# A change to a kernel

A Trainium2 kernel in Tile. Each change is traced through the code before it is run; then its result is given, and at the end why.

## The inputs

From the reference program:

~~~python
D_MODEL = 2048
BATCH = 1
SEQ = 256
DEPTH = 1
CTX_LEN = 256
GRID_W = 64
Q_BLOCK = 128
ROPE_THETA = 10000.0
EPS = 1e-6
ADA_CHUNKS = 6
A_HEADS = 16
A_KV_HEADS = 4
A_HEAD_DIM = 128
B_HEADS = 8
B_HEAD_DIM = 64
B_V_DIM = 2 * B_HEAD_DIM
A_Q = A_HEADS * A_HEAD_DIM
A_KV = A_KV_HEADS * A_HEAD_DIM
B_QK = B_HEADS * 2 * B_HEAD_DIM
B_V = B_HEADS * B_V_DIM
KV_WIDTH = 2 * A_KV + B_QK + B_V
IN_WIDTH = KV_WIDTH + A_Q + B_QK + 2 * D_MODEL
D_FF = -(-8 * D_MODEL // (3 * 256)) * 256
kernel_name = "hybrid_gqa_diffattn_prefix_dit_block"
_drawn_inputs = setup_inputs
def setup_inputs(seed: int = 0) -> dict:
    key = jax.random.key(seed)
    ks = jax.random.split(key, 24)
    f32 = jnp.float32
    L = DEPTH
    def w(k, shape, fan_in, s=1.0):
        return jax.random.normal(k, shape, f32) * (s * fan_in ** -0.5)
    def gain(k, shape):
        return 1.0 + 0.05 * jax.random.normal(k, shape, f32)
    return {
        'x': jax.random.normal(ks[0], (BATCH, SEQ, D_MODEL), f32),
        'c': jax.random.normal(ks[1], (BATCH, D_MODEL), f32),
        'ctx': jax.random.normal(ks[2], (BATCH, CTX_LEN, D_MODEL), f32),
        'c_ctx': jax.random.normal(ks[3], (D_MODEL,), f32),
        'w_ada': w(ks[4], (L, D_MODEL, ADA_CHUNKS * D_MODEL), D_MODEL, 0.5),
        'b_ada': 0.02 * jax.random.normal(ks[5], (L, ADA_CHUNKS * D_MODEL), f32),
        'norm1_g': gain(ks[6], (L, D_MODEL)),
        'w_in': w(ks[7], (L, D_MODEL, IN_WIDTH), D_MODEL),
        'q_norm_a': gain(ks[8], (L, A_HEAD_DIM)),
        'k_norm_a': gain(ks[9], (L, A_HEAD_DIM)),
        'q_norm_b': gain(ks[10], (L, B_HEAD_DIM)),
        'k_norm_b': gain(ks[11], (L, B_HEAD_DIM)),
        'lam_q1': 0.1 * jax.random.normal(ks[12], (L, B_HEAD_DIM), f32),
        'lam_k1': 0.1 * jax.random.normal(ks[13], (L, B_HEAD_DIM), f32),
        'lam_q2': 0.1 * jax.random.normal(ks[14], (L, B_HEAD_DIM), f32),
        'lam_k2': 0.1 * jax.random.normal(ks[15], (L, B_HEAD_DIM), f32),
        'subln_g': gain(ks[16], (L, B_V_DIM)),
        'w_br_a': w(ks[17], (L, A_Q, D_MODEL), A_Q),
        'w_br_b': w(ks[18], (L, B_V, D_MODEL), B_V),
        'w_out': w(ks[19], (L, D_MODEL, D_MODEL), D_MODEL),
        'norm2_g': gain(ks[20], (L, D_MODEL)),
        'w_ff_gate': w(ks[21], (L, D_MODEL, D_FF), D_MODEL),
        'w_ff_up': w(ks[22], (L, D_MODEL, D_FF), D_MODEL),
        'w_ff_down': w(ks[23], (L, D_FF, D_MODEL), D_FF),
    }
def setup_inputs(seed=0):
    import zlib
    import numpy as np
    out = dict(_drawn_inputs(seed))
    spreads = {}
    factors = {'norm1_g': 8.0,
     'q_norm_a': 8.0,
     'k_norm_a': 8.0,
     'q_norm_b': 8.0,
     'k_norm_b': 8.0,
     'lam_q1': 8.0,
     'lam_k1': 4.166,
     'lam_q2': 64.0,
     'lam_k2': 8.0,
     'subln_g': 7.505,
     'norm2_g': 3.681}
    for name, (base, spread) in spreads.items():
        noise = np.random.default_rng([zlib.crc32(name.encode()), seed]).standard_normal(out[name].shape)
        drawn = base * np.exp(spread * noise) if base else spread * noise
        out[name] = __import__('jax').numpy.asarray(drawn.astype(out[name].dtype))
    for name, factor in factors.items():
        out[name] = (out[name] * factor).astype(out[name].dtype)
    return out
~~~

## The kernel

This version passes the check below. Parts that the changes do not touch are left out, as marked.

~~~python
import math
from contextlib import ExitStack, nullcontext
import numpy as np
import concourse.bass as bass
import concourse.tile as tile
from concourse import mybir
from concourse._compat import with_exitstack
from concourse.masks import make_identity
F32 = mybir.dt.float32
F32R = mybir.dt.float32r
AF = mybir.ActivationFunctionType
ALU = mybir.AluOpType
AX = mybir.AxisListType
P = 128
D = 2048
NKT = D // P
SEQ = 256
CTX = 256
GRID_W = 64
ROPE_THETA = 10000.0
EPS = 1e-6
AH, AKV, AD = 16, 4, 128
BH, BD, BV = 8, 64, 128
KVW = 3072
# ... lines 25 to 28 left out
DFF = 5632
LAM_INIT = 0.8 - 0.6 * math.exp(-0.3 * 0)
CG = 512
WK = 2
WRAW = 7
BIG = 15
WHI = 3
WLO = 3
TURN = 3
TURN2 = 5
STEPS = ((0, 1), (1, 1), (2, 2), (4, 4), (8, 4), (12, 4))
@with_exitstack
def hybrid_block(ctx: ExitStack, tc: tile.TileContext, t: dict, out: bass.AP):
    nc = tc.nc
    big = ctx.enter_context(tc.tile_pool(name="big", bufs=BIG))
    wp = ctx.enter_context(tc.tile_pool(name="wp", bufs=3))
    tab = ctx.enter_context(tc.tile_pool(name="tab", bufs=1))
    scr = ctx.enter_context(tc.tile_pool(name="scr", bufs=2))
    sm = ctx.enter_context(tc.tile_pool(name="sm", bufs=4))
    dram = ctx.enter_context(tc.tile_pool(name="dram", bufs=1, space=bass.MemoryType.DRAM))
    psum = ctx.enter_context(tc.tile_pool(name="psum", bufs=2, space=bass.MemoryType.PSUM))
    def big_tile(name, dt=F32):
        return big.tile([P, 2048], dt, tag="big", name=name)
    def mm_ps(name="mm"):
        return psum.tile([P, CG], F32, tag="mm", bufs=4, name=name)
    def tp_ps(name="tp"):
        return psum.tile([P, CG], F32, tag="tp", bufs=2, name=name)
    def s_ps(name="s"):
        return psum.tile([P, CG], F32, tag="s", bufs=2, name=name)
    def scratch(name, n=CG, dt=F32, tag="scr", bufs=3):
        return scr.tile([P, n], dt, tag=tag, bufs=bufs, name=name)
    def small(name, n):
        return sm.tile([P, n], F32, tag=f"sm{n}", name=name)
    ident = tab.tile([P, P], F32, name="ident")
    make_identity(nc, ident)
    neghalf = tab.tile([P, 8], F32, name="neghalf")
    nc.gpsimd.memset(neghalf, -0.5)
    ones = tab.tile([P, 32], F32, name="ones")
    nc.gpsimd.memset(ones, 1.0)
    cst = scratch("cst", CG, tag="sq", bufs=2).rearrange("p (k m) -> p k m", m=32)
    nc.gpsimd.memset(cst, 0.0)
    head = scratch("head", P)[0:80, :]
    nc.sync.dma_start(out=head, in_=t["head"])
    warm = small("warm", 1)
    nc.scalar.activation(out=warm, in_=neghalf[:, 0:1], func=AF.Silu)
    sums = tab.tile([P, 24], F32, name="sums")
    ssq, r_tok = sums[:, 0:16].rearrange("p (i q) -> p i q", i=4), sums[:, 20:24]
    nc.gpsimd.memset(sums, EPS)
    tok_in = {}
    def load_tokens(src, i):
        tok_in[i] = big_tile(f"tok{i}")
        for h in range(2):
            nc.sync.dma_start(out=tok_in[i][:, h * 2 * CG:(h + 1) * 2 * CG],
                              in_=src[0, i % 2 * P:(i % 2 + 1) * P, h * 2 * CG:(h + 1) * 2 * CG])
    load_tokens(t["x"], 2)
    nc.scalar.activation(out=head[0:32, :], in_=head[0:32, :], func=AF.Silu)
    hps = tp_ps("hps")
    nc.tensor.transpose(out=hps[:, 0:80], in_=head, identity=ident[0:80, 0:80])
    nc.vector.tensor_copy(out=cst[:, :, 0:2], in_=hps[:, 0:32].rearrange("p (w k) -> p k w", w=2))
    vt = tab.tile([P, 80], F32, name="vt")
    nc.vector.tensor_copy(out=vt, in_=hps[:, 0:80])
    sc = vt[:, 0:32].rearrange("p (w k) -> p w k", w=2)
    bada = vt[:, 32:64]
    g1 = vt[:, 64:80]
    last_pow = []
    def rstd_of(ss, n, dim, name, by=1.0):
        r = small(name, n)
        nc.vector.tensor_scalar(out=r, in0=ss, scalar1=by / dim, scalar2=EPS * by, op0=ALU.mult, op1=ALU.add)
        last_pow.append(nc.gpsimd.tensor_tensor(out=r, in0=r, in1=neghalf[:, 0:n], op=ALU.pow))
        return r
    def squares_act(i, c0=CG, c1=3 * CG, late=None):
        mid = tok_in[i][:, c0:c1]
        with tc.issue_after(late.ins) if late else nullcontext():
            nc.scalar.activation(out=mid, in_=mid, func=AF.Square, scale=D ** -0.5, accum_out=ssq[:, i, 0:1])
    def squares_dve(i, parts=(0, 3), late=None):
        with tc.issue_after(late.ins) if late else nullcontext():
            for n, q in enumerate(parts):
                src = tok_in[i][:, q * CG:(q + 1) * CG]
                dst = src if q else scratch("junk", tag="p", bufs=4)
                held = nc.vector.scalar_tensor_tensor(out=dst, in0=src, scalar=1.0 / D, in1=src, op0=ALU.mult, op1=ALU.mult,
                                                      accum_out=ssq[:, i, 1 + n:2 + n])
        return held
    def row_norm(i):
        r = r_tok[:, i:i + 1]
        nc.vector.tensor_reduce(out=r, in_=ssq[:, i, :], axis=AX.X, op=ALU.add)
        last_pow.append(nc.gpsimd.tensor_tensor(out=r, in0=r, in1=neghalf[:, 0:1], op=ALU.pow))
        xt = tok_in[i][:, 0:P]
        nc.vector.tensor_scalar(out=xt, in0=xt, scalar1=r, scalar2=None, op0=ALU.mult)
    r_of = []
    def spread_rstd():
        r_all = big_tile("r_all")[:, 0:4 * P].rearrange("p (i c) -> p i c", i=4)
        r_of.append(r_all)
        diag = scratch("diag")
        nc.vector.tensor_tensor(out=diag.rearrange("p (i c) -> p i c", i=4), in0=ident.unsqueeze(1).to_broadcast([P, 4, P]),
                                in1=r_tok.unsqueeze(2).to_broadcast([P, 4, P]), op=ALU.mult)
        ps = tp_ps("r_all")
        for g in range(4):
            nc.tensor.matmul(ps[32 * g:32 * g + 32, :], lhsT=ones, rhs=diag, start=True, stop=True)
        nc.scalar.copy(out=r_all, in_=ps.rearrange("p (i c) -> p i c", i=4))
    tok_t = {}
    def load_turned(q):
        tok_t[q] = big_tile(f"tok_t{q}").rearrange("p (i k c) -> p i k c", i=4, c=P)
        k0 = 1 if q == 0 else 0
        for i, nm in ((2, "x_t"), (0, "ctx_t")):
            nc.sync.dma_start(out=tok_t[q][:, i:i + 2, k0:], in_=t[nm][q].rearrange("p i (k c) -> p i k c", c=P)[:, :, k0:])
    def small_loads():
        kept = tab.tile([P, BV + AD + BD], F32, name="kept")
        nc.sync.dma_start(out=kept, in_=t["kept"].partition_broadcast(P).rearrange("p l d -> p (l d)"))
        used = scratch("used", 4 * BD + AD + BD, tag="p", bufs=4)
        nc.sync.dma_start(out=used, in_=t["used"].partition_broadcast(P).rearrange("p l d -> p (l d)"))
        turns_in = scratch("cs", 2 * AD + 2 * BD, tag="p", bufs=4)
        nc.sync.dma_start(out=turns_in, in_=t["rope"])
        lamv = used[:, 0:4 * BD].rearrange("p (i c) -> p i c", i=4)
        gains = {"ka": kept[:, BV:BV + AD], "kb": kept[:, BV + AD:], "qa": used[:, 4 * BD:4 * BD + AD], "qb": used[:, 4 * BD + AD:]}
        cosin = {"a": turns_in[:, 0:2 * AD].rearrange("p (i w c) -> p i w c", i=2, w=2),
                 "b": turns_in[:, 2 * AD:].rearrange("p (i w c) -> p i w c", i=2, w=2)}
        return lamv, kept[:, 0:BV], gains, cosin
    rope = {}
    neglam = sums[:, 8:9]
    def tables():
        for br, hd in (("a", AD), ("b", BD)):
            half = hd // 2
            for qk in ("q", "k"):
                g, tb = gains[qk + br], tab.tile([P, 2, 2, hd], F32, name=f"rp_{qk}{br}")
                for i in range(2):
                    for w in range(2):
                        for h in range(2):
                            nc.gpsimd.tensor_tensor(out=tb[:, i, w, h * half:(h + 1) * half], in0=cosin[br][:, i, w, :],
                                                    in1=g[:, h * half:(h + 1) * half], op=ALU.mult)
                rope[qk + br] = tb
    def lambdas():
        nc.vector.tensor_scalar(out=gsub, in0=gsub, scalar1=1.0 - LAM_INIT, scalar2=None, op0=ALU.mult)
        nc.vector.tensor_tensor(out=lamv[:, 0:2, :], in0=lamv[:, 0:2, :], in1=lamv[:, 2:4, :], op=ALU.mult)
        lam = small("lam", 2)
        nc.vector.tensor_reduce(out=lam, in_=lamv[:, 0:2, :], axis=AX.X, op=ALU.add)
        nc.scalar.activation(out=lam, in_=lam, func=AF.Exp)
        nc.vector.tensor_tensor(out=neglam, in0=lam[:, 1:2], in1=lam[:, 0:1], op=ALU.subtract)
        nc.vector.tensor_scalar(out=neglam, in0=neglam, scalar1=-LAM_INIT, scalar2=None, op0=ALU.add)
    last_hi, last_lo = [], []
    def load_raw(r0, c0, n=2):
        raw = wp.tile([P, WK, CG], F32, tag="wraw", bufs=WRAW, name="wraw")
        nc.sync.dma_start(out=raw[:, 0:n], in_=w_in[r0:r0 + P, c0:c0 + n * CG].rearrange("p (k c) -> p k c", c=CG))
        return raw
    def load_pair(r0, c0):
        return split_w(load_raw(r0, c0), WK)
    def load_w(src, r0, c0, nk=WK, in_big=False):
        raw = wp.tile([P, WK, CG], F32, tag="wraw", bufs=WRAW, name="wraw")
        nc.sync.dma_start(out=raw[:, 0:nk], in_=src[r0:r0 + nk * P, c0:c0 + CG].rearrange("(k p) c -> p k c", p=P))
        return split_w(raw, nk, in_big)
    def split_w(raw, nk, in_big=False, late=None):
        if in_big:
            both = big_tile("wbig", F32R).rearrange("p (h k c) -> p h k c", h=2, c=CG)
            hi, lo = both[:, 0], both[:, 1]
        else:
            hi = wp.tile([P, WK, CG], F32R, tag="whi", bufs=WHI, name="whi")
            lo = wp.tile([P, WK, CG], F32R, tag="wlo", bufs=WLO, name="wlo")
        with tc.issue_after(late[0].ins) if late else nullcontext():
            last_hi.append(nc.scalar.copy(out=hi[:, 0:nk], in_=raw[:, 0:nk]))
        with tc.issue_after(late[1].ins) if late else nullcontext():
            last_lo.append(nc.vector.tensor_tensor(out=lo[:, 0:nk], in0=raw[:, 0:nk], in1=hi[:, 0:nk].bitcast(F32), op=ALU.subtract))
        return hi, lo
    def mm3(ps, ah, al, wh, wl, first, last, skip=False):
        nc.tensor.matmul(ps, lhsT=ah, rhs=wh, start=first, stop=False, skip_group_check=skip)
        nc.tensor.matmul(ps, lhsT=ah, rhs=wl, start=False, stop=False, skip_group_check=skip)
        return nc.tensor.matmul(ps, lhsT=al, rhs=wh, start=False, stop=last, skip_group_check=skip)
    def split(hi, lo, src):
        nc.scalar.copy(out=hi, in_=src)
        return nc.vector.tensor_tensor(out=lo, in0=src, in1=hi.bitcast(F32), op=ALU.subtract)
    class Parts:
        def __init__(self, name, nkt):
            self.name, self.nkt, self.tiles = name, nkt, {}
        def tile4(self, g):
            if g not in self.tiles:
                self.tiles[g] = big_tile(f"{self.name}{g}", F32R).rearrange("p (h k c) -> p h k c", h=2, c=SEQ)
            return self.tiles[g]
        def at(self, kt, c0=0, n=SEQ):
            v = self.tile4(kt // 4)
            return v[:, 0, kt % 4, c0:c0 + n], v[:, 1, kt % 4, c0:c0 + n]
        def four(self, g, c0=0, n=SEQ):
            v = self.tile4(g)
            return v[:, 0, :, c0:c0 + n], v[:, 1, :, c0:c0 + n]
    w_in = t["w_in"][0]
    w_ada = t["w_ada"][0]
    xT = Parts("xT", NKT)
    acc = {}
    for nm, n in (("ka", 1), ("va", 1), ("kb", 2), ("vb", 2)):
        acc[nm] = [big_tile(f"{nm}{i}") for i in range(n)]
    kv_of = [("ka", 0), ("va", 0), ("kb", 0), ("kb", 1), ("vb", 0), ("vb", 1)]
    def ada_cond(k0, nk):
        ncol = nk * P
        kk = 2 * CG // ncol
        n0 = k0 * P * 2 * D // (P * 2 * CG)
        mod = []
        for part in range(2):
            aps = s_ps("ada")
            held = []
            for q in range(0, NKT, kk):
                wt = wp.tile([P, 2 * CG], F32, tag="wraw", bufs=WRAW, name="wada").rearrange("p (k c) -> p k c", c=ncol)
                nc.sync.dma_start(out=wt, in_=t["ada_t"][n0].rearrange("p (k c) -> p k c", c=ncol))
                n0 += 1
                held += [(q + j, wt[:, j, :]) for j in range(kk)]
                last = q + kk == NKT
                if len(held) < 4 * kk and not last:
                    continue
                for k, rhs in held:
                    g = k % 4
                    last_pe[0] = nc.tensor.matmul(aps[32 * g:32 * g + 32, 0:ncol], lhsT=cst[:, k, :], rhs=rhs, start=(k < 4), stop=(k >= NKT - 4))
                held = []
                if last:
                    asb = scratch("asb")
                    last_asb.append(nc.scalar.copy(out=asb[:, 0:ncol], in_=aps[:, 0:ncol]))
                yield None
                if last:
                    atp = tp_ps("atp")
                    for j in range(nk):
                        nc.tensor.transpose(out=atp[:, j * P:(j + 1) * P], in_=asb[:, j * P:(j + 1) * P], identity=ident)
                    m = small(f"mod{part}", 8)
                    mv = m[:, 0:2 * nk].rearrange("p (j w) -> p j w", w=2)
                    nc.vector.tensor_reduce(
                        out=mv, in_=atp[:, 0:ncol].rearrange("p (j g m) -> p j m g", g=4, m=32)[:, :, 0:2, :],
                        axis=AX.X, op=ALU.add)
                    nc.vector.tensor_tensor(out=mv, in0=mv,
                                            in1=bada[:, part * NKT + k0: part * NKT + k0 + nk].unsqueeze(2).to_broadcast([P, nk, 2]), op=ALU.add)
                    mod.append(mv)
        shift, scale = mod
        nc.vector.scalar_tensor_tensor(out=scale, in0=scale, scalar=1.0,
                                       in1=g1[:, k0:k0 + nk].unsqueeze(2).to_broadcast([P, nk, 2]), op0=ALU.add, op1=ALU.mult)
        cond_of[k0] = (shift, scale)
    last_pe, last_asb = [None], []
    cond_of = {}
    cT_of = {}
    def modulated(k0, nk):
        shift, scale = cond_of[k0]
        cT = big_tile("cT", F32R).rearrange("p (h k c) -> p h k c", h=2, c=CTX)
        cT_of[k0] = cT
        for w in range(2):
            for j in range(0, nk, 2):
                hx = scratch("hx")
                m = min(2, nk - j)
                kt, i0 = k0 + j, 2 - 2 * w
                v, k = (xT.tile4(kt // 4), kt % 4) if w == 0 else (cT, j)
                for jj in range(m):
                    z = hx[:, jj * SEQ:(jj + 1) * SEQ]
                    s_c, b_c = scale[:, j + jj, w:w + 1], shift[:, j + jj, w:w + 1]
                    nc.vector.scalar_tensor_tensor(out=z.rearrange("p (i c) -> p i c", i=2), in0=tok_t[kt // 4][:, i0:i0 + 2, kt % 4 + jj, :],
                                                   scalar=s_c, in1=r_of[0][:, i0:i0 + 2, :], op0=ALU.mult, op1=ALU.mult)
                    hi, lo = [v[:, x, k + jj, :] for x in range(2)]
                    nc.scalar.activation(out=hi, in_=z, func=AF.Identity, bias=b_c)
                    nc.vector.scalar_tensor_tensor(out=lo, in0=z, scalar=b_c, in1=hi.bitcast(F32), op0=ALU.add, op1=ALU.subtract)
                yield None
    firsts, last_first, first_hi = {}, [], []
    def keep_busy(n):
        idle = mm_ps("idle")
        with tc.issue_after(last_pe[0].ins):
            for _ in range(n):
                nc.tensor.transpose(out=idle[:, 0:P], in_=ident, identity=ident)
    turned_first = {}
    def turn_first(tok):
        turned_first[tok] = tp_ps("xtp")[:, 0:P]
        last_pe[0] = nc.tensor.transpose(out=turned_first[tok], identity=ident, in_=tok_in[tok][:, 0:P])
    def mod_first(tok):
        k0, nk = steps[0]
        shift, scale = cond_of[k0]
        w, c0 = (0, (tok - 2) * P) if tok >= 2 else (1, tok * P)
        if k0 not in cT_of:
            cT_of[k0] = big_tile("cT", F32R).rearrange("p (h k c) -> p h k c", h=2, c=CTX)
        tp = turned_first[tok]
        hx = scratch("hx")[:, 0:P]
        v = xT.tile4(0) if w == 0 else cT_of[k0]
        hi, lo = [v[:, x, 0, c0:c0 + P] for x in range(2)]
        first_hi.append(nc.scalar.activation(out=hi, in_=tp, func=AF.Identity, scale=scale[:, 0, w:w + 1], bias=shift[:, 0, w:w + 1]))
        nc.vector.tensor_scalar(out=hx, in0=tp, scalar1=scale[:, 0, w:w + 1], scalar2=shift[:, 0, w:w + 1], op0=ALU.mult, op1=ALU.add)
        last_first.append(nc.vector.tensor_tensor(out=lo, in0=hx, in1=hi.bitcast(F32), op=ALU.subtract))
        firsts[tok] = hi, lo
    def kv_first(tok, cgs):
        hi, lo = firsts[tok]
        ps = {cg: mm_ps() for cg in cgs}
        for cg in cgs:
            wh, wl = ws0[cg]
            nc.tensor.matmul(ps[cg], lhsT=hi, rhs=wh, start=True, stop=False)
            nc.tensor.matmul(ps[cg], lhsT=lo, rhs=wh, start=False, stop=False)
        for cg in cgs:
            last_pe[0] = nc.tensor.matmul(ps[cg], lhsT=hi, rhs=ws0[cg][1], start=False, stop=True)
        for cg in cgs:
            nm, idx = kv_of[cg]
            dst = acc[nm][idx][:, tok * CG:(tok + 1) * CG]
            if cg in (0, 4):
                nc.vector.tensor_copy(out=dst, in_=ps[cg])
            else:
                nc.scalar.copy(out=dst, in_=ps[cg])
    paired = {}
    def kv_group(k0, nk, cg, first=False):
        nm, idx = kv_of[cg]
        toks = (2, 3, 0, 1)
        ps = {}
        for tok in toks:
            ps[tok] = mm_ps()
        by = 1 if first else WK
        order = [(j, tok) for jj in range(0, nk, by) for tok in toks for j in range(jj, min(jj + by, nk))]
        wt = {}
        for n, (j, tok) in enumerate(order):
            if j // WK not in wt:
                if nk > 1:
                    wt[j // WK] = load_w(w_in, (k0 + j) * P, cg * CG, WK)
                else:
                    if cg % 2 == 0:
                        two = load_pair(k0 * P, cg * CG) if cg else load_w(w_in, k0 * P, 0, 1)
                        paired.update({cg + x: [h[:, x:x + 1] for h in two] for x in range(2)})
                    wt[0] = paired[cg]
            wh, wl = wt[j // WK]
            if tok >= 2:
                ah, al = xT.at(k0 + j, (tok - 2) * P, P)
            else:
                s0 = max(k for k in cT_of if k <= k0 + j)
                ah, al = [cT_of[s0][:, x, k0 + j - s0, tok * P:(tok + 1) * P] for x in range(2)]
            mm3(ps[tok], ah, al, wh[:, j % WK], wl[:, j % WK], j == 0, j == nk - 1)
            if j == nk - 1:
                dst = acc[nm][idx][:, tok * CG:(tok + 1) * CG]
                if first:
                    nc.scalar.copy(out=dst, in_=ps[tok])
                else:
                    nc.vector.tensor_tensor(out=dst, in0=ps[tok], in1=dst, op=ALU.add)
            if (n + 1) % (4 if first else 8) == 0 and n + 1 < len(order):
                yield None
        yield None
    def ada_pieces(a, chunk):
        for kt, hf in [(kt, hf) for kt in range(NKT) for hf in range(2)]:
            wt = wp.tile([P, 1024], F32, tag="wraw", bufs=WRAW, name="wada2")
            nc.sync.dma_start(out=wt, in_=w_ada[kt * P:(kt + 1) * P, chunk * D + hf * 1024: chunk * D + (hf + 1) * 1024])
            dst = a[:, hf * 1024:(hf + 1) * 1024]
            yield None
            with tc.issue_after(last_lo[-1].ins):
                if kt == 0:
                    nc.vector.tensor_scalar(out=dst, in0=wt, scalar1=sc[:, 0, 0:1], scalar2=None, op0=ALU.mult)
                else:
                    nc.vector.scalar_tensor_tensor(out=dst, in0=wt, scalar=sc[:, 0, kt:kt + 1], in1=dst, op0=ALU.mult, op1=ALU.add)
    row_d = dram.tile([4, 4, CG], F32, name="row_d")
    def rows_of(n, name):
        r = scratch(name)
        nc.gpsimd.dma_start(out=r, in_=t["rows"][n])
        return r
    def ada_row(a, i, sb, gr=None):
        ps = s_ps("adac")
        for g in range(4):
            nc.tensor.matmul(ps[32 * g:32 * g + 32, :], lhsT=ones, rhs=a[:, g * CG:(g + 1) * CG], start=True, stop=True)
        nc.vector.tensor_tensor(out=sb, in0=ps, in1=sb, op=ALU.add)
        if gr is not None:
            nc.vector.scalar_tensor_tensor(out=sb, in0=sb, scalar=1.0, in1=gr, op0=ALU.add, op1=ALU.mult)
        nc.gpsimd.dma_start(out=row_d[i], in_=sb.rearrange("(g m) c -> g m c", m=32)[:, 0, :])
    def ada_everywhere(name, i):
        a = big_tile(name)
        nc.gpsimd.dma_start(out=a, in_=row_d[i].rearrange("(l g) c -> l (g c)", l=1).partition_broadcast(P).rearrange("p l d -> p (l d)"))
        return a
    def norm_rope(src, br, qk, tok):
        hd = AD if br == "a" else BD
        nh = CG // hd
        half = hd // 2
        sq = scratch("sq", tag="sq", bufs=2)
        nc.scalar.activation(out=sq, in_=src, func=AF.Square)
        ss = small("ss", nh)
        nc.vector.tensor_reduce(out=ss, in_=sq.rearrange("p (h d) -> p h d", d=hd), axis=AX.X, op=ALU.add)
        r = rstd_of(ss, nh, hd, "rstd", hd if qk == "q" else 1.0)
        s3 = src.rearrange("p (h d) -> p h d", d=hd)
        o = scratch("nr", tag="nr", bufs=2)
        o3 = o.rearrange("p (h d) -> p h d", d=hd)
        if tok is None:
            nc.vector.tensor_tensor(out=o3, in0=s3, in1=gains["k" + br].unsqueeze(1).to_broadcast([P, nh, hd]), op=ALU.mult)
        else:
            tb = rope[qk + br]
            nc.vector.tensor_tensor(out=o3, in0=s3, in1=tb[:, tok, 0, :].unsqueeze(1).to_broadcast([P, nh, hd]), op=ALU.mult)
            b3 = sq.rearrange("p (h d) -> p h d", d=hd)
            nc.vector.tensor_tensor(out=b3, in0=s3, in1=tb[:, tok, 1, :].unsqueeze(1).to_broadcast([P, nh, hd]), op=ALU.mult)
            nc.vector.tensor_tensor(out=o3[:, :, 0:half], in0=o3[:, :, 0:half], in1=b3[:, :, half:hd], op=ALU.subtract)
            nc.vector.tensor_tensor(out=o3[:, :, half:hd], in0=o3[:, :, half:hd], in1=b3[:, :, 0:half], op=ALU.add)
        nc.vector.tensor_tensor(out=o3, in0=o3, in1=r.unsqueeze(2).to_broadcast([P, nh, hd]), op=ALU.mult)
        return o
    kT = {}
    def keys(br, idx):
        kT[br, idx] = [big_tile(f"k{br}T{idx}", F32R).rearrange("p (h k) -> p h k", h=4) for _ in range(2)]
        held = None
        for tok in (0, 1, 2, 3, None):
            if tok is not None:
                o = norm_rope(acc["k" + br][idx][:, tok * CG:(tok + 1) * CG], br, "k", None if tok < 2 else tok - 2)
            if held:
                h_o, h_tok = held
                tp = tp_ps("ktp")
                for h in range(4):
                    nc.tensor.transpose(out=tp[:, h * P:(h + 1) * P], in_=h_o[:, h * P:(h + 1) * P], identity=ident)
                dst = [k[:, :, h_tok * P:(h_tok + 1) * P] for k in kT[br, idx]]
                src = tp.rearrange("p (h q) -> p h q", h=4)
                split(*dst, src)
            held = None if tok is None else (o, tok)
            yield None
    v_a = []
    def values_a():
        va = acc["va"][0]
        hi, lo = big_tile("vah", F32R), big_tile("val", F32R)
        v_a.extend(v.rearrange("p (t c) -> p t c", c=CG) for v in (hi, lo))
        for tok in range(4):
            sl = slice(tok * CG, (tok + 1) * CG)
            split(hi[:, sl], lo[:, sl], va[:, sl])
            yield None
    a_done = []
    def keys_a():
        yield from keys("a", 0)
        yield from values_a()
        a_done.append(True)
    def take(gen, n):
        for _ in range(n):
            if next(gen, gen) is gen:
                return
    def drain(gen):
        for _ in gen:
            pass
    def ada_later():
        for i, chunk in enumerate((2, 4, 3)):
            a = big_tile(f"ada{chunk}")
            rows = []
            for n, _ in enumerate(ada_pieces(a, chunk)):
                if n == 2 * NKT - 3:
                    rows.append(rows_of(i, "adac_sb"))
                if n == 2 * NKT - 2 and chunk == 4:
                    rows.append(rows_of(4, "adac_g"))
                yield None
            ada_row(a, i, *rows)
    late = []
    def after(n, fn):
        late.append([n, fn])
    def tick():
        for e in list(late):
            e[0] -= 1
            if e[0] <= 0:
                late.remove(e)
                e[1]()
    def flush():
        while late:
            late.pop(0)[1]()
    BATCH = ((), (1, 4), (0, 1, 2, 3), (0, 1, 2, 3), (0, 1, 2, 3), ())
    steps = STEPS
    squares_act(2)
    squares_dve(2)
    row_norm(2)
    turn_first(2)
    keep_busy(6)
    drain(ada_cond(*steps[0]))
    ws0 = {}
    def hold(cg, late=None):
        n = 2 if cg else 1
        wh, wl = split_w(raws[cg], n, late=late)
        for j in range(n):
            ws0[cg + j] = wh[:, j], wl[:, j]
    raws = {cg: load_raw(0, cg * CG) for cg in (2, 4)}
    load_tokens(t["x"], 3)
    raws[0] = load_raw(0, 0, 1)
    for tok in (0, 1):
        load_tokens(t["ctx"], tok)
    keep_busy(6)
    mod_first(2)
    hold(2, (last_asb[-1], last_first[-1]))
    hold(4, (first_hi[-1], squares_dve(3, (0,), last_lo[-1])))
    squares_act(3, CG, 4 * CG, last_hi[-1])
    kv_first(2, (2, 3))
    kv_first(2, (4, 5))
    keep_busy(4)
    for tok, todo in ((3, ((2, (0,)), (3, (2, 3)), (3, (4, 5)), (3, (0,)))),
                      (0, ((0, (2, 3)), (0, (4, 5)), (0, (0,)))), (1, ((1, (2, 3)), (1, (4, 5)), (1, (0,))))):
        if tok < 2:
            squares_act(tok, late=last_hi[-1])
            squares_dve(tok, late=last_lo[-1])
        row_norm(tok)
        with tc.issue_after(last_pe[0].ins):
            turn_first(tok)
        mod_first(tok)
        if tok == 3:
            hold(0, (first_hi[-1], last_first[-1]))
        for of in todo:
            kv_first(*of)
    group_1 = kv_group(0, 2, 1, True)
    next(group_1)
    load_turned(0)
    spread_rstd()
    drain(ada_cond(*steps[1]))
    drain(modulated(*steps[1]))
    later = ada_later()
    later_keys = iter(())
    for si, (k0, nk) in enumerate(steps):
        if si == 0:
            continue
        last = si == len(steps) - 1
        nxt = iter(()) if last else ada_cond(*steps[si + 1])
        mod = iter(()) if last else modulated(*steps[si + 1])
        if 2 <= si < 5:
            load_turned(si - 1)
        if si == 2:
            lamv, gsub, gains, cosin = small_loads()
        if si == 4:
            with tc.issue_after(last_lo[-1].ins):
                lambdas()
            tables()
        if last:
            later_keys = keys("b", 0)
        for n, cg in enumerate((1, 2, 3, 0, 4, 5) if si == 1 else (2, 3, 0, 4, 5, 1)):
            for half, _ in enumerate(group_1 if si == 1 and cg == 1 else kv_group(k0, nk, cg)):
                if half == 0 and n in BATCH[si]:
                    take(nxt, 1)
                if si == 3 and n >= 4:
                    take(later, 2)
                elif si > 3:
                    take(later, 1)
                if last and n > 0:
                    take(later_keys, 1)
            if n >= 4:
                drain(nxt)
                take(mod, 2)
        drain(mod)
    def project(src, hl, nkt, c0, evac, kt0=0, side=None, head=1, tail=1, hook=None, in_big=(), wt=None, halves=False):
        ps = [mm_ps() for _ in range(2)]
        nt = nkt // WK
        order = [(i, tk) for i in range(nt) for tk in range(2)]
# ... lines 548 to 550 left out
        wt = {} if wt is None else wt
        for n, (i, tk) in enumerate(order):
            if i not in wt:
                wt[i] = load_w(src, i * WK * P, c0, in_big=i in in_big)
            wh, wl = wt[i]
            cols = (slice(0, CG),)
            if halves and n + 1 == len(order):
                cols = (slice(0, CG // 2), slice(CG // 2, CG))
            for c in cols:
                for j in range(WK):
                    k = i * WK + j
                    ah, al = hl.at(kt0 + k, tk * P, P)
                    mm3(ps[tk][:, c], ah, al, wh[:, j, c], wl[:, j, c], k == 0, k == nkt - 1, c.start > 0)
                if len(cols) > 1:
                    evac(tk, ps[tk], c)
            if len(cols) == 1 and i == nt - 1 and (tail > 1 or tk == 1):
                for x in ([tk] if tail > 1 else range(2)):
                    evac(x, ps[x])
# ... lines 569 to 577 left out
    def o_raw(h, n=1):
        if h // 8 not in o_tiles:
            o_tiles[h // 8] = big_tile(f"o{h // 8}")
        return o_tiles[h // 8][:, h % 8 * SEQ:(h % 8 + n) * SEQ]
    def o_parts(g):
        hi, lo = oT.four(g)
        split(hi, lo, o_raw(g * 4, 4).rearrange("p (k c) -> p k c", k=4))
    def softmax(sp):
        mx = small("mx", 1)
        nc.vector.tensor_reduce(out=mx, in_=sp, axis=AX.X, op=ALU.max, negate=True)
        p = scratch("p", tag="p", bufs=4)
        rs = small("rs", 1)
        nc.scalar.activation(out=p, in_=sp, func=AF.Exp, bias=mx, accum_out=rs)
        nc.vector.reciprocal(out=rs, in_=rs)
        return p, rs
    def q_evac(qT, br):
        def norm(tk, ps):
            o = norm_rope(ps, br, "q", tk)
            def turn():
                tp = tp_ps("qtp")
                for h in range(4):
                    nc.tensor.transpose(out=tp[:, h * P:(h + 1) * P], in_=o[:, h * P:(h + 1) * P], identity=ident)
                src = tp.rearrange("p (h q) -> p h q", h=4)
                split(qT[:, 0, :, tk * P:(tk + 1) * P], qT[:, 1, :, tk * P:(tk + 1) * P], src)
            after(5, turn)
        def f(tk, ps):
            if tk == 0:
                norm(tk, ps)
            else:
                after(2, lambda: norm(tk, ps))
        return f
    q_of = {}
    def q_group(br, grp):
        qT = big_tile("qT", F32R).rearrange("p (h k c) -> p h k c", h=2, c=SEQ)
        q_of[br, grp] = qT
        return project(w_in, xT, NKT, (QA0 if br == "a" else QB0) + grp * CG, q_evac(qT, br), side=side_work)
    def front(br, u):
        grp, hh = unit(br, u)
        qT = q_of[br, grp]
        pr = []
        if br == "a":
            for i in range(2):
                sp = s_ps()
                kh, kl = [k[:, grp, :] for k in kT["a", 0]]
                qh, ql = [qT[:, x, hh, i * P:(i + 1) * P] for x in range(2)]
                mm3(sp, qh, ql, kh, kl, True, True)
                p, rs = softmax(sp)
                nc.scalar.mul(out=p, in_=p, mul=rs)
                pr.append(p)
            return pr
        tk = u % 2
        sps = [s_ps() for _ in range(2)]
        for n, (x, y) in enumerate(((0, 0), (0, 1), (1, 0))):
            for i in range(2):
                rows = slice(i * BD, (i + 1) * BD)
                nc.tensor.matmul(sps[i], lhsT=qT[rows, x, hh, tk * P:(tk + 1) * P], rhs=kT["b", grp][y][rows, hh, :],
                                 start=(n == 0), stop=(n == 2))
        for i in range(2):
            pr.append(softmax(sps[i]))
        (p0, r0), (p1, r1) = pr
        nc.vector.tensor_tensor(out=r1, in0=r1, in1=neglam, op=ALU.mult)
        nc.scalar.mul(out=p1, in_=p1, mul=r1)
        nc.vector.scalar_tensor_tensor(out=p0, in0=p0, scalar=r0, in1=p1, op0=ALU.mult, op1=ALU.add)
        return [p0]
    pair, last_o = [], []
    def back(br, u, pr):
# ... lines 644 to 648 left out
        else:
            pT = scratch("pT", tag="pTb", bufs=2).rearrange("p (k c) -> p k c", k=4)
        for i, p in enumerate(pr):
            tp = tp_ps("ptp")
            for kt in range(4):
                nc.tensor.transpose(out=tp[:, kt * P:(kt + 1) * P], in_=p[:, kt * P:(kt + 1) * P], identity=ident)
            src = tp.rearrange("p (k q) -> p k q", k=4)
            if br == "a":
                c0 = hh % 2 * SEQ + i * P
                split(*[x[:, :, c0:c0 + P] for x in pT], src)
            else:
                nc.scalar.copy(out=pT, in_=src)
        yield None
        if br == "a" and hh % 2 == 0:
            return
        op = tp_ps("o")
        if br == "a":
            for kt in range(4):
                vh, vl = [v[:, kt, grp * AD:(grp + 1) * AD] for v in v_a]
                mm3(op, vh, vl, pT[0][:, kt, :], pT[1][:, kt, :], kt == 0, kt == 3)
            last_o.append(nc.scalar.copy(out=o_raw(grp * 4 + hh - 1, 2), in_=op))
            return
        vb = acc["vb"][grp].rearrange("p (t c) -> p t c", c=CG)
        tk = u % 2
        on = scratch("on", BV, tag="on", bufs=2)
# ... lines 674 to 682 left out
        tp = tp_ps("otp")
        nc.tensor.transpose(out=tp[:, 0:P], in_=on, identity=ident)
        nc.scalar.copy(out=o_raw(AH + grp * 4 + hh)[:, tk * P:(tk + 1) * P], in_=tp[:, 0:P])
    def unit(br, u):
        return (u // 4, u % 4) if br == "a" else (u // 8, u // 2 % 4)
    gate_d = dram.tile([2, 2, P, D], F32, name="gate_d")
    prod_d = dram.tile([2, P, D], F32, name="prod_d")
    def to_dram(dst, cg):
        def f(tk, ps):
            g = scratch("gate")
            nc.scalar.copy(out=g, in_=ps)
            nc.gpsimd.dma_start(out=dst[tk, :, cg * CG:(cg + 1) * CG], in_=g)
        return f
# ... lines 696 to 698 left out
    def side_work():
        if next(chores[-1], chores[-1]) is chores[-1] and not quiet:
            turns[0] += 1
            take(later, 1 if turns[0] % (3 if a_done else 2) else 0)
# ... lines 703 to 730 left out
    def on():
        for w in list(work):
            if next(w, w) is w:
                work.remove(w)
# ... lines 735 to 762 left out
    for _ in fill:
# ... lines 764 to 766 left out
    for cg in range(4):
# ... lines 768 to 783 left out
        def gated(tk, ps):
            g = gs[tk]
            nc.vector.tensor_tensor(out=g, in0=ps, in1=g, op=ALU.mult)
            nc.vector.tensor_tensor(out=m[tk], in0=m[tk], in1=g, op=ALU.add)
            after(2 + tk, turn(tk))
        def turn(tk, cg=cg, m=m):
            def f():
                tp = tp_ps("mtp")
                for j in range(4):
                    nc.tensor.transpose(out=tp[:, j * P:(j + 1) * P], in_=m[tk][:, j * P:(j + 1) * P], identity=ident)
                hi, lo = mT.four(cg, tk * P, P)
                split(hi, lo, tp.rearrange("p (h q) -> p h q", h=4))
            return f
        gates = load_gated()
        for k, _ in enumerate(project(w_bra, oT, AH, cg * CG, gated)):
# ... lines 799 to 810 left out
    x2_d = dram.tile([2, P, D], F32, name="x2_d")
    def row_piece(name, i, cg):
        r = scratch(name, tag="p", bufs=4)
        nc.gpsimd.dma_start(out=r, in_=row_d[i, cg:cg + 1, :].partition_broadcast(P).rearrange("p l d -> p (l d)"))
        return r
# ... lines 816 to 827 left out
            def scaled():
                nc.vector.tensor_tensor(out=xn[tk][:, cg * CG:(cg + 1) * CG], in0=y, in1=s2, op=ALU.mult)
# ... lines 830 to 854 left out
    def first_weights(xs, in_big, behind):
        for x in xs:
            raw = wp.tile([P, WK, CG], F32, tag="wraw", bufs=WRAW, name="wraw")
            nc.sync.dma_start(out=raw, in_=w_g[x * WK * P:(x + 1) * WK * P, 0:CG].rearrange("(k p) c -> p k c", p=P))
            first_w[x] = split_w(raw, WK, in_big, behind)
    def tail_hook(i, tk):
        last = NKT // WK - 1
        if i == last:
            if tk == 0:
                first_weights(range(3), True, (last_hi[-3], last_lo[-3]))
            take(norm2_of[tk], 1)
            if tk == 0:
                first_weights((3,), False, (last_hi[-1], last_lo[-1]))
        if tk == 1 and i >= last - 1:
            take(norm2_of[0], 2)
            if i == last - 1:
                first_weights((4, 5), False, (last_hi[-1], last_norm[-1]))
    def head_hook(i, tk):
        if tk == 0 and i >= NKT // WK - 2:
            take(norm2_of[1], 2)
    for cg in range(4):
        drain(project(w_out, mT, NKT, cg * CG, out_evac(cg), **(dict(tail=TURN2, hook=tail_hook, in_big=(6, 7)) if cg == 3 else {})))
    NFT = DFF // P
    fT = Parts("fT", NFT)
    turn_d = dram.tile([2 * (DFF // CG), P, CG], F32, name="turn_d")
    def turned(src, dst_hi, dst_lo, cg, tk):
        part = scratch("fpart", tag="nr", bufs=2)
        nc.vector.transpose(out=part, in_=src)
        whole = scratch("fturn", tag="sq", bufs=2)
        held = turn_d[2 * cg + tk]
        nc.gpsimd.dma_start(out=held, in_=part)
        blocks = held.rearrange("(a i) (k b j) -> b i k a j", a=4, k=4, b=4)
        for b in range(4):
            nc.gpsimd.dma_start(out=whole[32 * b:32 * b + 32].rearrange("p (k a j) -> p k a j", k=4, a=4), in_=blocks[b])
        after(10 + 2 * tk, lambda: split(dst_hi, dst_lo, whole.rearrange("p (k q) -> p k q", k=4)))
    for cg in range(DFF // CG):
# ... lines 891 to 894 left out
        def g_evac(tk, ps):
            nc.scalar.activation(out=act[tk], in_=ps, func=AF.Silu)
        def u_evac(tk, ps):
            nc.vector.tensor_tensor(out=act[tk], in0=ps, in1=act[tk], op=ALU.mult)
            turned(act[tk], *fT.four(cg, tk * P, P), cg, tk)
# ... lines 900 to 910 left out
    for cg in range(4):
        xr = {}
        def d_evac(tk, ps, c=slice(0, CG)):
            if tk not in xr:
                xr[tk] = scratch("xr2", tag="p", bufs=4)
                nc.gpsimd.dma_start(out=xr[tk], in_=x2_d[tk, :, cg * CG:(cg + 1) * CG])
            y = scratch("y")[:, c]
            c0, c1 = cg * CG + c.start, cg * CG + c.stop
            nc.vector.tensor_tensor(out=y, in0=ps[:, c], in1=a5[:, c0:c1], op=ALU.mult)
            nc.vector.tensor_tensor(out=y, in0=y, in1=xr[tk][:, c], op=ALU.add)
            (nc.sync if cg == 3 else nc.gpsimd).dma_start(out=out[0, tk * P:(tk + 1) * P, c0:c1], in_=y)
        drain(project(w_d, fT, NFT, cg * CG, d_evac, tail=TURN if cg == 3 else 1, halves=cg == 3))
_INS = ["x", "c", "ctx", "c_ctx", "w_ada", "b_ada", "norm1_g", "w_in", "q_norm_a", "k_norm_a", "q_norm_b", "k_norm_b",
        "lam_q1", "lam_k1", "lam_q2", "lam_k2", "subln_g", "w_br_a", "w_br_b", "w_out", "norm2_g",
        "w_ff_gate", "w_ff_up", "w_ff_down"]
def _rope_table(head_dim):
    n = head_dim // 4
    f = (np.float32(ROPE_THETA) ** (-np.arange(n, dtype=np.float32) / np.float32(n))).astype(np.float32)
    rows = SEQ // GRID_W
    row = np.repeat(np.arange(rows, dtype=np.float32), GRID_W)
    col = np.tile(np.arange(GRID_W, dtype=np.float32), rows)
    ang = np.concatenate([row[:, None] * f, col[:, None] * f], axis=-1).astype(np.float32)
    return np.stack([np.cos(ang), np.sin(ang)], axis=1).astype(np.float32)
def kernel(**inputs):
# ... lines 935 to 952 left out
    for k0, nk in STEPS:
        kk = 8 // nk
# ... lines 955 to 957 left out
    for name, a in given.items():
        arrays[f"in_{name}_dram"] = a
        t[name] = nc.dram_tensor(f"in_{name}_dram", a.shape, mybir.dt.from_np(a.dtype), kind="ExternalInput").ap()
    out = nc.dram_tensor("out_0_dram", (1, SEQ, D), F32, kind="ExternalOutput").ap()
# ... lines 962 to 966 left out
~~~

## The check

Each version is built for the chip and then run in the instruction-level simulator with its race detector on. The run must end, and the outputs must be finite and agree with the reference within bounds. A version can fail by a data race, a semaphore race, a deadlock, NaN or inf, wrong values, a read of memory that it has not written, or a refusal by the build. The simulator fills memory that was never written with NaN and refuses most reads of bytes that still belong to an earlier tile. Tile gives a tile its slot at its first write; tiles of one tag take their slots in the order in which the code first writes them, while other ready work may be reordered; a deadlock over slots is found when the kernel is built.

## Change 1, to the kernel above

~~~diff
--- before.py
+++ after.py
@@ -96,10 +96,10 @@
         nc.vector.tensor_scalar(out=r, in0=ss, scalar1=by / dim, scalar2=EPS * by, op0=ALU.mult, op1=ALU.add)
         last_pow.append(nc.gpsimd.tensor_tensor(out=r, in0=r, in1=neghalf[:, 0:n], op=ALU.pow))
         return r
-    def squares_act(i, c0=CG, c1=3 * CG, late=None):
+    def squares_act(i, c0=CG, c1=3 * CG, late=None, to=0):
         mid = tok_in[i][:, c0:c1]
         with tc.issue_after(late.ins) if late else nullcontext():
-            nc.scalar.activation(out=mid, in_=mid, func=AF.Square, scale=D ** -0.5, accum_out=ssq[:, i, 0:1])
+            nc.scalar.activation(out=mid, in_=mid, func=AF.Square, scale=D ** -0.5, accum_out=ssq[:, i, to:to + 1])
     def squares_dve(i, parts=(0, 3), late=None):
         with tc.issue_after(late.ins) if late else nullcontext():
             for n, q in enumerate(parts):
@@ -122,8 +122,9 @@
         nc.vector.tensor_tensor(out=diag.rearrange("p (i c) -> p i c", i=4), in0=ident.unsqueeze(1).to_broadcast([P, 4, P]),
                                 in1=r_tok.unsqueeze(2).to_broadcast([P, 4, P]), op=ALU.mult)
         ps = tp_ps("r_all")
-        for g in range(4):
-            nc.tensor.matmul(ps[32 * g:32 * g + 32, :], lhsT=ones, rhs=diag, start=True, stop=True)
+        square = scratch("square", P, tag="nr", bufs=2)
+        nc.gpsimd.memset(square, 1.0)
+        nc.tensor.matmul(ps, lhsT=square, rhs=diag, start=True, stop=True)
         nc.scalar.copy(out=r_all, in_=ps.rearrange("p (i c) -> p i c", i=4))
     tok_t = {}
     def load_turned(q):
@@ -228,11 +229,12 @@
                 n0 += 1
                 held += [(q + j, wt[:, j, :]) for j in range(kk)]
                 last = q + kk == NKT
-                if len(held) < 4 * kk and not last:
+                if nk > 1 and len(held) < 4 * kk and not last:
                     continue
                 for k, rhs in held:
                     g = k % 4
-                    last_pe[0] = nc.tensor.matmul(aps[32 * g:32 * g + 32, 0:ncol], lhsT=cst[:, k, :], rhs=rhs, start=(k < 4), stop=(k >= NKT - 4))
+                    with tc.issue_after(last_pe[0].ins) if k0 == 1 and k == held[0][0] else nullcontext():
+                        last_pe[0] = nc.tensor.matmul(aps[32 * g:32 * g + 32, 0:ncol], lhsT=cst[:, k, :], rhs=rhs, start=(k < 4), stop=(k >= NKT - 4))
                 held = []
                 if last:
                     asb = scratch("asb")
@@ -284,8 +286,9 @@
                 nc.tensor.transpose(out=idle[:, 0:P], in_=ident, identity=ident)
     turned_first = {}
     def turn_first(tok):
-        turned_first[tok] = tp_ps("xtp")[:, 0:P]
-        last_pe[0] = nc.tensor.transpose(out=turned_first[tok], identity=ident, in_=tok_in[tok][:, 0:P])
+        turned_first[tok] = [tp[:, 0:P] for tp in (tp_ps("xtp"), mm_ps("xtp") if tok == 2 else tp_ps("xtp"))]
+        for tp in turned_first[tok]:
+            last_pe[0] = nc.tensor.transpose(out=tp, identity=ident, in_=tok_in[tok][:, 0:P])
     def mod_first(tok):
         k0, nk = steps[0]
         shift, scale = cond_of[k0]
@@ -296,19 +299,16 @@
         hx = scratch("hx")[:, 0:P]
         v = xT.tile4(0) if w == 0 else cT_of[k0]
         hi, lo = [v[:, x, 0, c0:c0 + P] for x in range(2)]
-        first_hi.append(nc.scalar.activation(out=hi, in_=tp, func=AF.Identity, scale=scale[:, 0, w:w + 1], bias=shift[:, 0, w:w + 1]))
-        nc.vector.tensor_scalar(out=hx, in0=tp, scalar1=scale[:, 0, w:w + 1], scalar2=shift[:, 0, w:w + 1], op0=ALU.mult, op1=ALU.add)
+        first_hi.append(nc.scalar.activation(out=hi, in_=tp[0], func=AF.Identity, scale=scale[:, 0, w:w + 1], bias=shift[:, 0, w:w + 1]))
+        nc.vector.tensor_scalar(out=hx, in0=tp[1], scalar1=scale[:, 0, w:w + 1], scalar2=shift[:, 0, w:w + 1], op0=ALU.mult, op1=ALU.add)
         last_first.append(nc.vector.tensor_tensor(out=lo, in0=hx, in1=hi.bitcast(F32), op=ALU.subtract))
         firsts[tok] = hi, lo
     def kv_first(tok, cgs):
         hi, lo = firsts[tok]
         ps = {cg: mm_ps() for cg in cgs}
-        for cg in cgs:
-            wh, wl = ws0[cg]
-            nc.tensor.matmul(ps[cg], lhsT=hi, rhs=wh, start=True, stop=False)
-            nc.tensor.matmul(ps[cg], lhsT=lo, rhs=wh, start=False, stop=False)
-        for cg in cgs:
-            last_pe[0] = nc.tensor.matmul(ps[cg], lhsT=hi, rhs=ws0[cg][1], start=False, stop=True)
+        for n, (x, y) in enumerate(((hi, 0), (lo, 0), (hi, 1)) if tok == 2 else ((hi, 0), (hi, 1), (lo, 0))):
+            for cg in cgs:
+                last_pe[0] = nc.tensor.matmul(ps[cg], lhsT=x, rhs=ws0[cg][y], start=(n == 0), stop=(n == 2))
         for cg in cgs:
             nm, idx = kv_of[cg]
             dst = acc[nm][idx][:, tok * CG:(tok + 1) * CG]
@@ -486,15 +486,17 @@
     mod_first(2)
     hold(2, (last_asb[-1], last_first[-1]))
     hold(4, (first_hi[-1], squares_dve(3, (0,), last_lo[-1])))
-    squares_act(3, CG, 4 * CG, last_hi[-1])
+    squares_act(3, CG, 2 * CG, last_hi[-1])
+    squares_act(3, 2 * CG, 4 * CG, last_hi[-1], 2)
     kv_first(2, (2, 3))
     kv_first(2, (4, 5))
     keep_busy(4)
-    for tok, todo in ((3, ((2, (0,)), (3, (2, 3)), (3, (4, 5)), (3, (0,)))),
+    ada_1 = ada_cond(*steps[1])
+    for tok, todo in ((3, ((3, (2, 3)), (3, (4, 5)), (2, (0,)), (3, (0,)))),
                       (0, ((0, (2, 3)), (0, (4, 5)), (0, (0,)))), (1, ((1, (2, 3)), (1, (4, 5)), (1, (0,))))):
         if tok < 2:
-            squares_act(tok, late=last_hi[-1])
-            squares_dve(tok, late=last_lo[-1])
+            squares_act(tok, CG, 4 * CG, (last_hi, first_hi)[tok][-1])
+            squares_dve(tok, (0,), (last_lo, last_first)[tok][-1])
         row_norm(tok)
         with tc.issue_after(last_pe[0].ins):
             turn_first(tok)
@@ -503,11 +505,13 @@
             hold(0, (first_hi[-1], last_first[-1]))
         for of in todo:
             kv_first(*of)
+            if tok == 0 or of == (1, (2, 3)):
+                take(ada_1, 1)
     group_1 = kv_group(0, 2, 1, True)
     next(group_1)
     load_turned(0)
     spread_rstd()
-    drain(ada_cond(*steps[1]))
+    drain(ada_1)
     drain(modulated(*steps[1]))
     later = ada_later()
     later_keys = iter(())
~~~

### Trace

1. Diff in order.
 - `squares_act` gains `to`, the column of `ssq[:, i, to:to + 1]`.
 - `spread_rstd`: four 32-column matmuls become one, with a new tile `square`, [128,128] F32, tag "nr", bufs 2, filled by GpSimd.
 - `ada_cond`: for nk == 1 the held batch is flushed per DMA tile. For k0 == 1 the first matmul of a batch gets an ordering edge. Bank tag "s".
 - `turn_first`: two transposes, into tags "tp" and "mm" (tok 2) or "tp" twice.
 - `mod_first`: ScalarE reads `tp[0]`, VectorE reads `tp[1]`.
 - `kv_first`: new order of the three products, tag "mm".
 - Driver: squares of tok 3 split into two ScalarE calls; toks 0 and 1 move columns 1536 to 2047 to ScalarE; `todo` for tok 3 is reordered; `ada_1` is interleaved.

2. Does every column read by `row_norm` have a writer? `nc.gpsimd.memset(sums, EPS)` fills all 24 columns. Tok 2: ScalarE col 0 (512:1536), VectorE cols 1 and 2, col 3 = EPS. Tok 3: ScalarE col 0 (512:1024), ScalarE col 2 (1024:2048), VectorE col 1 (0:512), col 3 = EPS. Elements 0 to 2047 are counted once. Toks 0 and 1: col 0 (512:2048), col 1 (0:512), while col 2 keeps EPS, so the sum holds 2e-6 in place of 1e-6. Against a mean square near 1 that shifts the rstd by about 5e-7 relative, which is far below visible error.

3. Do the in-place squares destroy data needed later? `mid` begins at 512 and `row_norm` scales only `[:, 0:P]`. The q = 0 part writes to `junk`, because `dst = src if q else scratch(...)`. Columns 0:128 stay intact. `neglam = sums[:, 8:9]` is tok 2's column 0. It is written in `lambdas()` at si == 4, long after, and `to=2` for tok 3 is column 14, so nothing overlaps.

4. `spread_rstd`: `square` is written by `nc.gpsimd.memset(square, 1.0)` before its only read. GpSimd writes SBUF here, which is legal. The matmul has K=128, M=128, N=512 into a [128,512] F32 tile, one full bank. Out[m, n] = sum over p of 1 * diag[p, n] = r_tok[n % 128, n // 128] on all 128 partitions, the same as the four groups of 32. The start flag clears the whole bank in four quadrants, and one matmul fills it. The tag "nr" is also used by `norm_rope` and `turned` with 512 columns, so its slot size does not grow. Its later tenants wait for this matmul's release, and the matmul waits on nothing later.

5. `ada_cond` with nk = 1: ncol = 128, kk = 8, so q = 0 and 8. Old: 16 entries flushed at q = 8. New: q = 0 flushes k = 0..7, q = 8 flushes k = 8..15. Could the start bits break a sum? g = k % 4; k = 0..3 start, one per quadrant; k = 12..15 stop, one per quadrant. The Trainium skill's PSUM page says that a first matmul clears bits over bank times written quadrants, so the four groups are independent. No other matmul enters that bank between the two flushes, since live tiles never share one. `asb` is copied only if `last`. For nk > 1 the condition reduces to the old one.

6. How many yields does step (1,1) have, and are all pieces run? Takes happen after each of the three `kv_first` of tok 0 and after (1,(2,3)): four takes.
 - Take 1: part 0, k 0..7.
 - Take 2: part 0, k 8..15, and the copy to `asb`.
 - Take 3: transposes, reduce and bias into mod0; part 1, k 0..7.
 - Take 4: part 1, k 8..15, and its copy.
 - `drain(ada_1)`: transposes, mod1, `cond_of[1]`.
 `modulated(*steps[1])` comes after the drain, so `cond_of[1]` exists. The index `n0` starts at 1*128*4096/(128*1024) = 4 and takes 4, 5, 6, 7, consecutive as before.

7. Can the ordering edges form a loop? `last_pe[0]` is set by `turn_first(2)` long before k0 == 1. Each edge points to a TensorE instruction traced earlier. The test `k == held[0][0]` picks q = 0 and q = 8. The edge for k = 8 goes to a kv matmul whose inputs come from earlier lines. The other edges use `last_hi`/`first_hi` (ScalarE) and `last_lo`/`last_first` (VectorE) on instructions of their own engine. At tok 1 `first_hi[-1]` is tok 0's. All edges point backwards.

8. Tag "tp" has two slots. Does a double `turn_first` starve? Sequence: hps, xtp2, atp0, atp1, xtp3a, xtp3b, xtp0a, xtp0b, atp (take 3), xtp1a, xtp1b, r_all, atp. While xtp2 is held, atp0 takes the slot left by hps, and atp1 follows atp0's reduce. xtp3a and xtp3b need atp1 reduced and `mod_first(2)` done, both traced before. Each xtp pair is read in the directly following `mod_first`, with no tp tile asked for in between. Take 3 comes after `mod_first(0)`, and its atp is reduced within the same resume. No tile waits on a later line.

9. Tag "mm", four slots: xtp2b, idle, idle, then cg 2 and 3, then 4 and 5. xtp2b is released by `mod_first(2)`, before the kv tiles. The idle tiles are written and never read. `kv_first` holds at most two at a time and evacuates them in the same call. Four slots are enough.

10. Tag "s", two slots: the part 0 tile lives from take 1 to take 2, the part 1 tile from take 3 to take 4. Tag "wraw", seven slots: four from the first ada, three raws, then ada_1's four reuse slots whose matmuls lie earlier, then group_1's. Tag "whi", three slots: holds 2, 4 and 0; group_1's tile waits for the (1,(2,3)) matmuls, traced before it. Tag "sm8", four slots: two mods of step 0 plus two of step 1. The third comes in take 3 and fits beside the first two. Tag "scr", three slots: `asb` of part 1 spans take 4 to the drain, and only `diag` joins it.

11. Are the two transposed copies legal and equal? Both transpose the same `tok_in[tok][:, 0:P]` after `row_norm` scaled it, F32 to F32. ScalarE and VectorE now read separate banks, and each instruction has one PSUM tensor input. `hi` and `hx` come from identical values, so lo = hx - hi still holds the residue.

12. `kv_first`: for tok 2 the pairs are hi·wh, lo·wh, hi·wl; for the others hi·wh, hi·wl, lo·wh. n = 0 starts and n = 2 stops, per cg, each cg in its own bank. `last_pe[0]` is the final matmul. `(2, (0,))` moves behind two tok 3 calls, but `hold(0, ...)` still precedes the `for of in todo` loop, so `ws0[0]` is set. Each (tok, cg) pair is evacuated once into its own 512 columns.

13. The riskiest new access is the second `xtp` tile per token with only two "tp" slots, beside the interleaved atp. It closes because `mod_first(tok)` follows `turn_first(tok)` directly and take 3 falls after both reads. The smaller EPS change is harmless. No fault was found, so the forecast is that the version runs to the end with matching outputs.

Verdict before the run: it passes the check (chance of passing: 90 in 100).

### Result

The version passed the check. It also gave the right result on a Trainium2 chip.

## Why change 1 passed

A near version deadlocked:

~~~text
DeadlockException: Deadlock detected!
Tile atp_149 (needed by I-150, InstMatmult from kernel.py::246) is waiting for a slot of tag 'tp' of pool 'psum' (bufs=2); all of that tag's slots are held by xtp_115, xtp_116.
Tile wraw_426 (needed by I-427, InstDMACopy from kernel.py::177) is waiting for a slot of tag 'wraw' (without tag= or offset=, a tile's tag is its name) of pool 'wp' (bufs=7); all of that tag's slots are held by wada_318, wada_338, wada_361, wada_395, wraw_183, wraw_185, wraw_190.
If the tiles on a line above must be live at the same time, raise bufs= for their tag or give some of them another tag.
  line 966, in kernel: with tile.TileContext(nc) as tc:
~~~

From that version to this one:

~~~diff
--- before.py
+++ after.py
@@ -287,5 +287,5 @@
     turned_first = {}
     def turn_first(tok):
-        turned_first[tok] = [tp_ps("xtp")[:, 0:P] for _ in range(2)]
+        turned_first[tok] = [tp[:, 0:P] for tp in (tp_ps("xtp"), mm_ps("xtp") if tok == 2 else tp_ps("xtp"))]
         for tp in turned_first[tok]:
             last_pe[0] = nc.tensor.transpose(out=tp, identity=ident, in_=tok_in[tok][:, 0:P])
~~~

The place nearest to breaking is `turn_first(2)`. Its transposed tiles stay live across `drain(ada_cond(*steps[0]))`, because their only readers are in `mod_first(2)`, which needs `cond_of[0]`. That condition needs two `atp` tiles of tag "tp", which has two slots. The line that keeps it right is `mm_ps("xtp") if tok == 2 else tp_ps("xtp")`. Token 2 then holds one "tp" slot, `atp` cycles through the other, and the second copy takes one of four "mm" slots until `mod_first(2)`.

The near version put both copies in "tp". The message names it: `atp_149` waits while `xtp_115` and `xtp_116` hold both slots. Their release needs `mod_first(2)`, which needs `atp_149`: a cycle. The message's second line, `wraw_426` waiting on "wraw", is likely a consequence, since the differing lines leave that tag alone.

For tokens 3, 0 and 1 both copies may sit in "tp": `mod_first(tok)` follows with no "tp" tile between, and take 3 of `ada_1` falls after `mod_first(0)`. The deciding rule, that a tile keeps its slot until its last use, here the reads in `mod_first(2)`, shows in the message and the code. The version also gave the right result on a chip.

The trace in hindsight. The forecast was right. Step 8 decided it: with one `xtp2` in "tp", `atp0` takes the slot left by `hps`; step 9 places `xtp2b` in "mm" until `mod_first(2)`. Step 13 is false where it says the second tile closes "because `mod_first(tok)` follows `turn_first(tok)` directly": for token 2, two `keep_busy` calls and `ada_cond(*steps[0])` with two `atp` tiles stand between, and the "mm" choice closes it. The same wording in step 8, "directly following `mod_first`", holds for tokens 3, 0 and 1 only. The pass settles the changed epsilon sums of step 2 within the bounds and the slot order of steps 8 to 10 for the build. No step rested on left-out lines.

To carry over. When a change gives a tile a second copy in the same tag, count that tag's slots at each call site over everything traced between the copy's write and its last read, and look first for a producer of that reader's other operands that needs the same tag.
